# A change to a kernel

A Trainium2 kernel in Tile. Each change is traced through the code before it is run; then its result is given, and at the end why.

## The inputs

From the reference program:

~~~python
D_MODEL = 2048
BATCH = 1
SEQ = 512
DEPTH = 2
MEM_TOKENS = 256
EPS = 1e-6
ROPE_THETA = 10000.0
Q_BLOCK = 128
MLA_HEADS = D_MODEL // 256
QK_NOPE_DIM = 128
QK_ROPE_DIM = 64
QK_HEAD_DIM = QK_NOPE_DIM + QK_ROPE_DIM
V_HEAD_DIM = 128
Q_LORA_RANK = D_MODEL // 4
KV_LORA_RANK = D_MODEL // 8
MLA_WIDTH = MLA_HEADS * V_HEAD_DIM
CONV_WIDTH = D_MODEL // 4
CONV_K = 3
MEM_HEADS = 4
MEM_HEAD_DIM = D_MODEL // 16
MEM_WIDTH = MEM_HEADS * MEM_HEAD_DIM
MIX_WIDTH = MLA_WIDTH + CONV_WIDTH + MEM_WIDTH
IN_SPLITS = (Q_LORA_RANK, KV_LORA_RANK, QK_ROPE_DIM, CONV_WIDTH, CONV_WIDTH, CONV_WIDTH, MEM_WIDTH, MIX_WIDTH)
IN_COLS = Q_LORA_RANK + KV_LORA_RANK + QK_ROPE_DIM + 3 * CONV_WIDTH + MEM_WIDTH + MIX_WIDTH
kernel_name = "hybrid_mla_shortconv_memory_encoder"
_drawn_inputs = setup_inputs
def setup_inputs(seed: int = 0) -> dict:
    key = jax.random.key(seed)
    ks = jax.random.split(key, 16)
    f32 = jnp.float32
    def w(k, shape, fan_in):
        return jax.random.normal(k, shape, f32) * (fan_in ** -0.5)
    def gain(k, shape):
        return 1.0 + 0.02 * jax.random.normal(k, shape, f32)
    x = jax.random.normal(ks[0], (BATCH, SEQ, D_MODEL), f32)
    mem = jax.random.normal(ks[1], (BATCH, MEM_TOKENS, D_MODEL), f32)
    offset = jax.random.randint(ks[2], (BATCH, 1), 0, 4096, dtype=jnp.int32)
    positions = (offset + jnp.arange(SEQ, dtype=jnp.int32)[None, :]).astype(jnp.int32)
    return {
        "x": x,
        "mem": mem,
        "positions": positions,
        "pre_norm_g": gain(ks[3], (DEPTH, D_MODEL)),
        "w_in": w(ks[4], (DEPTH, D_MODEL, IN_COLS), D_MODEL),
        "q_norm_g": gain(ks[5], (DEPTH, Q_LORA_RANK)),
        "w_uq": w(ks[6], (DEPTH, Q_LORA_RANK, MLA_HEADS * QK_HEAD_DIM), Q_LORA_RANK),
        "kv_norm_g": gain(ks[7], (DEPTH, KV_LORA_RANK)),
        "w_ukv": w(ks[8], (DEPTH, KV_LORA_RANK, MLA_HEADS * (QK_NOPE_DIM + V_HEAD_DIM)), KV_LORA_RANK),
        "conv_w": w(ks[9], (DEPTH, CONV_K, CONV_WIDTH), CONV_K),
        "mem_norm_g": gain(ks[10], (DEPTH, D_MODEL)),
        "w_mk": w(ks[11], (DEPTH, D_MODEL, MEM_WIDTH), D_MODEL),
        "w_mv": w(ks[12], (DEPTH, D_MODEL, MEM_WIDTH), D_MODEL),
        "w_o": w(ks[13], (DEPTH, MIX_WIDTH, D_MODEL), MIX_WIDTH),
        "post_norm_g": gain(ks[14], (DEPTH, D_MODEL)),
    }
def setup_inputs(seed=0):
    import zlib
    import numpy as np
    out = dict(_drawn_inputs(seed))
    spreads = {}
    factors = {'q_norm_g': 8.0, 'kv_norm_g': 8.0, 'mem_norm_g': 8.0}
    for name, (base, spread) in spreads.items():
        noise = np.random.default_rng([zlib.crc32(name.encode()), seed]).standard_normal(out[name].shape)
        drawn = base * np.exp(spread * noise) if base else spread * noise
        out[name] = __import__('jax').numpy.asarray(drawn.astype(out[name].dtype))
    for name, factor in factors.items():
        out[name] = (out[name] * factor).astype(out[name].dtype)
    return out
~~~

## The kernel

This version passes the check below.

~~~python
import concourse.bass as bass
import concourse.tile as tile
from concourse import mybir
from concourse.masks import make_identity
F32 = mybir.dt.float32
F32R = mybir.dt.float32r
I32 = mybir.dt.int32
AF = mybir.ActivationFunctionType
ALU = mybir.AluOpType
AX = mybir.AxisListType
P = 128
D = 2048
S = 512
KT = D // P
NT = S // P
MT = 256
HEADS = 8
NOPE = 128
ROPE = 64
HALF = ROPE // 2
QR_ = 512
KVR = 256
EPS = 1e-6
O_Q, O_KV, O_PE = 0, 512, 768
O_GB, O_GC, O_XI, O_QM, O_G = 832, 1344, 1856, 2368, 2880
SC_MLA = 192 ** -0.5
SC_MEM = 128 ** -0.5
INV_FREQ = [
    1.0, 0.749894202, 0.562341332, 0.421696514, 0.316227764, 0.237137362, 0.177827939, 0.133352146,
    0.100000001, 0.0749894157, 0.0562341288, 0.0421696492, 0.0316227786, 0.0237137359, 0.0177827943,
    0.0133352149, 0.00999999978, 0.00749894232, 0.00562341325, 0.00421696482, 0.00316227786,
    0.00237137382, 0.00177827943, 0.00133352145, 0.00100000005, 0.000749894185, 0.000562341302,
    0.000421696488, 0.000316227786, 0.000237137385, 0.00017782794, 0.00013335215,
]
def inv_two_pi_parts(n, bits=12):
    from fractions import Fraction
    pi = Fraction(3141592653589793238462643383279502884197169399375105820974944592307816406286209, 10 ** 78)
    rest = 1 / (2 * pi)
    parts = []
    for _ in range(n):
        e = 0
        while rest * Fraction(2) ** e < 2 ** (bits - 1):
            e += 1
        m = int(rest * Fraction(2) ** e)
        part = Fraction(m) / Fraction(2) ** e
        parts.append(float(part))
        rest -= part
    return parts
MAGIC = 1.5 * 2.0 ** 23
TWO_PI = 6.283185307179586
PI_DOWN = 3.1415925
class Program:
    def __init__(self, nc, tc):
        self.nc = nc
        self.tc = tc
        self.steps = []
    def add(self, fn, descs=()):
        self.steps.append((list(descs), fn))
    def run(self, wraw, whi, wlo):
        nc = self.nc
        seq = [d for descs, _ in self.steps for d in descs]
        raws, outs = {}, {}
        state = {"dma": 0, "split": 0}
        def dma(upto):
            while state["dma"] < min(upto, len(seq)):
                c = state["dma"]
                t = wraw.tile([P, 1024], F32, tag="wr", name=f"wr{c}")
                off = 0
                for src in seq[c].srcs:
                    n = 1
                    for d in src.shape[1:]:
                        n *= d
                    dst = t[:, off:off + n]
                    if len(src.shape) == 3:
                        dst = dst.rearrange("p (a b) -> p a b", b=src.shape[2])
                    nc.sync.dma_start(dst, src)
                    off += n
                raws[c] = (t, off)
                state["dma"] += 1
        def split(upto):
            while state["split"] < min(upto, len(seq)):
                c = state["split"]
                dma(c + 1)
                t, n = raws.pop(c)
                if seq[c].alloc is None:
                    hi = whi.tile([P, 1024], F32R, tag="wh", name=f"wh{c}")
                    lo = wlo.tile([P, 1024], F32R, tag="wl", name=f"wl{c}")
                else:
                    hi, lo = seq[c].alloc(c)
                nc.scalar.copy(hi[:, :n], t[:, :n])
                nc.vector.tensor_tensor(lo[:, :n], t[:, :n], hi[:, :n].bitcast(F32), op=ALU.subtract)
                outs[c] = (hi, lo)
                state["split"] += 1
        c = 0
        for descs, fn in self.steps:
            args = []
            for k in range(len(descs)):
                split(c + 1)
                ahead = 1
                while c + ahead < len(seq) and (seq[c + ahead].early or ahead == 1):
                    ahead += 1
                dma(c + 2 + ahead - 1)
                split(c + ahead)
                args.append(outs.pop(c))
                c += 1
            fn(*args)
class Chunk:
    def __init__(self, *srcs, alloc=None, early=False):
        self.srcs = srcs
        self.alloc = alloc
        self.early = early
def encoder(tc, x, mem, positions, pre_norm_g, w_in, q_norm_g, w_uq, kv_norm_g, w_ukv, conv_w,
            mem_norm_g, w_mk, w_mv, w_o, post_norm_g, inv_freq, out):
    from contextlib import ExitStack
    nc = tc.nc
    depth = w_in.shape[0]
    pr = Program(nc, tc)
    es = ExitStack()
    def pool(name, bufs=1, **kw):
        return tc.tile_pool(name=name, bufs=bufs, reuse_waits="tile", **kw)
    const = es.enter_context(pool("const"))
    stat = es.enter_context(pool("stat", bufs=4))
    wraw = es.enter_context(pool("wraw", bufs=3))
    whi = es.enter_context(pool("whi", bufs=2))
    wlo = es.enter_context(pool("wlo", bufs=2))
    hpool = es.enter_context(pool("h"))
    big = es.enter_context(pool("big", bufs=4))
    mkv = es.enter_context(pool("mkv"))
    psA = es.enter_context(tc.tile_pool(name="psA", bufs=4, space=bass.MemoryType.PSUM))
    psS = es.enter_context(tc.tile_pool(name="psS", bufs=2, space=bass.MemoryType.PSUM))
    psM = es.enter_context(tc.tile_pool(name="psM", bufs=2, space=bass.MemoryType.PSUM))
    dram = es.enter_context(tc.tile_pool(name="dram", bufs=1, space=bass.MemoryType.DRAM))
    G = {}
    n_id, flip = [0], [0]
    def nm(s):
        n_id[0] += 1
        return f"{s}_{n_id[0]}"
    def add(*items):
        for o in items:
            if isinstance(o, tuple):
                pr.add(o[1], o[0])
            else:
                pr.add(o)
    def acc(w=512, dt=F32):
        return psA.tile([P, w], dt, tag="acc", name=nm("acc"))
    def psc(w=512, dt=F32):
        return psS.tile([P, w], dt, tag="sc", name=nm("sc"))
    def pms(w=512, dt=F32):
        return psM.tile([P, w], dt, tag="ms", name=nm("ms"))
    def ptr(dt=F32):
        flip[0] ^= 1
        return (pms if flip[0] else psc)(dt=dt)
    def small(w=1, tag="st"):
        return stat.tile([P, w], F32, tag=tag, name=nm("st"))
    def mm3(ps, a, b, first, last):
        (ah, al), (bh, bl) = a, b
        nc.tensor.matmul(ps, ah, bh, start=first, stop=False)
        nc.tensor.matmul(ps, ah, bl, start=False, stop=False)
        nc.tensor.matmul(ps, al, bh, start=False, stop=last)
    def split_to(hi, lo, src):
        nc.scalar.copy(hi, src)
        nc.vector.tensor_tensor(lo, src, hi.bitcast(F32), op=ALU.subtract)
    def rsqrt_mean(ssq, n, w=1):
        ms = small(w, "ms")
        nc.gpsimd.tensor_scalar(ms, ssq, 1.0 / n, EPS, op0=ALU.mult, op1=ALU.add)
        r = small(w, "r")
        nc.gpsimd.tensor_tensor(r, ms, G["mhalf"][:, :w], op=ALU.pow)
        return r
    def row(t, src):
        nc.scalar.dma_start(t, src.partition_broadcast(P))
    def setup():
        ident = const.tile([P, P], F32, name="ident")
        make_identity(nc, ident)
        identr = const.tile([P, P], F32R, name="identr")
        nc.vector.tensor_copy(identr, ident)
        mhalf = const.tile([P, 4], F32, name="mhalf")
        nc.gpsimd.memset(mhalf, -0.5)
        ones = const.tile([P, P], F32, name="ones")
        nc.gpsimd.memset(ones, 1.0)
        G.update(ident=ident, identr=identr, mhalf=mhalf, ones=ones)
    def tables():
        pool_ = G["ap"]
        n = NT * HALF
        scr = pool_.tile([P, 6, n], F32, tag="KH", name="ropescr")
        pi = const.tile([P, NT], I32, name="posi")
        with nc.allow_non_contiguous_dma("positions"):
            nc.scalar.dma_start(pi, positions.rearrange("o (t p) -> p (o t)", p=P))
        pf = const.tile([P, NT], F32, name="posf")
        nc.vector.tensor_copy(pf, pi)
        inv = const.tile([P, HALF], F32, name="inv")
        row(inv, inv_freq)
        ang, a2, q, f, tot, c = (scr[:, i, :] for i in range(6))
        for t in range(NT):
            nc.vector.tensor_scalar_mul(ang[:, t * HALF:(t + 1) * HALF], inv, pf[:, t:t + 1])
        a1 = pool_.tile([P, n], F32R, tag="KL", name="ra1")
        nc.vector.tensor_copy(a1, ang)
        nc.vector.tensor_tensor(a2, ang, a1.bitcast(F32), op=ALU.subtract)
        ti = pool_.tile([P, n], I32, tag="VH", name="rti")
        parts = inv_two_pi_parts(5)
        nc.vector.memset(tot, 0.0)
        terms = [(a, k) for k in range(4, -1, -1) for a in (a2, a1.bitcast(F32))]
        for a, k in terms:
            nc.vector.tensor_scalar_mul(ti, a, parts[k])
            nc.vector.scalar_tensor_tensor(f, a, parts[k], ti, op0=ALU.mult, op1=ALU.subtract)
            nc.vector.tensor_tensor(tot, tot, f, op=ALU.add)
        cos2 = const.tile([P, NT, 2, HALF], F32, name="cos2")
        sin2 = const.tile([P, NT, 2, HALF], F32, name="sin2")
        for shift, dst in ((0.0, None), (0.25, cos2)):
            src = tot
            if shift:
                nc.vector.tensor_scalar_add(q, tot, shift)
                src = q
            nc.vector.tensor_scalar(f, src, MAGIC, None, op0=ALU.add)
            nc.vector.tensor_scalar(f, f, MAGIC, None, op0=ALU.subtract)
            nc.vector.tensor_tensor(f, src, f, op=ALU.subtract)
            nc.vector.tensor_scalar_mul(f, f, TWO_PI)
            nc.vector.tensor_scalar(f, f, PI_DOWN, -PI_DOWN, op0=ALU.min, op1=ALU.max)
            nc.scalar.activation(c, f, AF.Sin)
            c3 = c.rearrange("p (t i) -> p t i", i=HALF)
            if dst is None:
                nc.vector.tensor_scalar_mul(sin2[:, :, 0, :], c3, -1.0)
                nc.vector.tensor_copy(sin2[:, :, 1, :], c3)
            else:
                nc.vector.tensor_copy(dst[:, :, 0, :], c3)
                nc.vector.tensor_copy(dst[:, :, 1, :], c3)
        G.update(cos2=cos2, sin2=sin2)
    def open_pool(key, name):
        def f():
            cm = pool(name)
            G[key + "_cm"] = cm
            G[key] = cm.__enter__()
        return f
    def close_pool(key):
        def f():
            G.pop(key + "_cm").__exit__(None, None, None)
            G.pop(key)
        return f
    def mem_begin():
        bp = G["bp"]
        G["mH"] = bp.tile([P, KT, MT], F32R, tag="mH", name=nm("mH"))
        G["mL"] = bp.tile([P, KT, MT], F32R, tag="mL", name=nm("mL"))
    def mem_chunk(l, c):
        def f():
            bp = G["bp"]
            cs = slice(c * 512, (c + 1) * 512)
            raw = bp.tile([P, 2, 512], F32, tag="x" if c % 2 else "hs", name=nm("mraw"), bufs=2)
            nc.scalar.dma_start(raw, mem[0].rearrange("(t p) c -> p t c", p=P)[:, :, cs])
            g = bp.tile([P, 512], F32, tag="mg", name=nm("mg"), bufs=2)
            row(g, mem_norm_g[l, cs])
            mg = bp.tile([P, 2, 512], F32, tag="g1" if c % 2 else "mn", name=nm("mn"))
            for t in range(2):
                nc.vector.tensor_tensor(mg[:, t, :], raw[:, t, :], g, op=ALU.mult)
            G[f"mraw{c}"] = (raw, mg)
        def b():
            raw = G[f"mraw{c}"][1]
            for q in range(2):
                ps = ptr()
                for j in range(2):
                    for t in range(2):
                        nc.tensor.transpose(ps[:, (2 * j + t) * P:(2 * j + t + 1) * P],
                                            raw[:, t, (2 * q + j) * P:(2 * q + j + 1) * P], G["ident"])
                kt = 4 * c + 2 * q
                split_to(G["mH"][:, kt:kt + 2, :], G["mL"][:, kt:kt + 2, :], ps.rearrange("p (j c) -> p j c", j=2))
        return f, b
    def mem_scale():
        mssq = const.tile([P, 2, 4], F32, name="mssq")
        for c in range(4):
            for t in range(2):
                nc.scalar.activation(psc(), G[f"mraw{c}"][0][:, t, :], AF.Square, accum_out=mssq[:, t, c:c + 1])
        ssq = const.tile([P, 2], F32, name="mssq2")
        nc.vector.tensor_reduce(ssq, mssq, axis=AX.X, op=ALU.add)
        ms = const.tile([P, 2], F32, name="mms")
        nc.gpsimd.tensor_scalar(ms, ssq, 1.0 / D, EPS, op0=ALU.mult, op1=ALU.add)
        rm = const.tile([P, 2], F32, name="rm")
        nc.gpsimd.tensor_tensor(rm, ms, G["mhalf"][:, :2], op=ALU.pow)
        rb = G["bp"].tile([P, 2, P], F32, tag="hs", name="rb", bufs=2)
        for t in range(2):
            nc.vector.tensor_scalar_mul(rb[:, t, :], G["ones"], rm[:, t:t + 1])
        G["rm"], G["rb"] = rm, rb
    def mem_scale_row():
        rrow = const.tile([P, MT], F32, name="rrow")
        ps = psc()
        for t in range(2):
            nc.tensor.matmul(ps[:, t * P:(t + 1) * P], G["rb"][:, t, :], G["ident"], start=True, stop=True)
        nc.scalar.copy(rrow, ps[:, :MT])
        G["rrow"] = rrow
    def pair_desc(w, col, kg, n=256):
        return Chunk(w[kg * 512:(kg + 1) * 512, col:col + n].rearrange("(a p) c -> p a c", p=P))
    def row_desc(w, col, kp, n=512, **kw):
        return Chunk(w[kp * 256:(kp + 1) * 256, col:col + n].rearrange("(a p) c -> p a c", p=P), **kw)
    def mem_proj(l):
        def kstep(pair, kg):
            def f(ch):
                hi, lo = (a.rearrange("p (j c) -> p j c", j=4) for a in ch)
                if kg == 0:
                    G[f"ma{pair}"] = [acc(), acc()]
                a = G[f"ma{pair}"]
                for i in range(2):
                    for j in range(4):
                        kt = 4 * kg + j
                        mm3(a[i][:, :MT],
                            (hi[:, j, i * P:(i + 1) * P], lo[:, j, i * P:(i + 1) * P]),
                            (G["mH"][:, kt, :], G["mL"][:, kt, :]), kt == 0, kt == KT - 1)
                if kg == 3:
                    if pair == 0:
                        G["mkf"] = mkv.tile([P, 4, MT], F32, tag="mkf", name=nm("mkf"))
                    for i in range(2):
                        nc.vector.tensor_tensor(G["mkf"][:, 2 * pair + i, :], a[i][:, :MT], G["rrow"], op=ALU.mult)
            return f
        def vstep(kp):
            def f(ch):
                hi, lo = (a.rearrange("p (j c) -> p j c", j=2) for a in ch)
                if kp == 0:
                    G["ma0"] = [acc(), acc()]
                a = G["ma0"]
                for t in range(2):
                    for j in range(2):
                        kt = 2 * kp + j
                        sl = slice(t * P, (t + 1) * P)
                        mm3(a[t], (G["mH"][:, kt, sl], G["mL"][:, kt, sl]),
                            (hi[:, j, :], lo[:, j, :]), kt == 0, kt == KT - 1)
                if kp == 7:
                    G["mvf"] = mkv.tile([P, 2, 512], F32, tag="mvf", name=nm("mvf"))
                    for t in range(2):
                        nc.scalar.activation(G["mvf"][:, t, :], a[t], AF.Copy, scale=G["rm"][:, t:t + 1])
            return f
        steps = []
        for kg in range(4):
            for pair in range(2):
                steps.append(([pair_desc(w_mk[l], pair * 256, kg)], kstep(pair, kg)))
        for kp in range(8):
            steps.append(([row_desc(w_mv[l], 0, kp)], vstep(kp)))
        return steps
    def alloc_h():
        G["h"] = [(hpool.tile([P, 4, S], F32R, tag=f"hH{g}", name=nm("hH")),
                   hpool.tile([P, 4, S], F32R, tag=f"hL{g}", name=nm("hL"))) for g in range(4)]
    def norm_tile(t, xt, l):
        bp = G["bp"]
        n = bp.tile([P, D], F32, tag="hs", name=nm("hs"), bufs=2)
        ssq = small()
        nc.scalar.activation(n, xt, AF.Square, accum_out=ssq)
        r = rsqrt_mean(ssq, D)
        nc.vector.scalar_tensor_tensor(n, xt, r, G["g1row"], op0=ALU.mult, op1=ALU.mult)
        return n
    def transpose_half(t, n, half):
        for q in (2 * half, 2 * half + 1):
            ps = ptr()
            for j in range(4):
                kt = 4 * q + j
                nc.tensor.transpose(ps[:, j * P:(j + 1) * P], n[:, kt * P:(kt + 1) * P], G["ident"])
            p3 = ps.rearrange("p (j c) -> p j c", j=4)
            split_to(G["h"][q][0][:, :, t * P:(t + 1) * P], G["h"][q][1][:, :, t * P:(t + 1) * P], p3)
    def load_g1(l):
        def f():
            G["g1row"] = G["bp"].tile([P, D], F32, tag="g1", name=nm("g1row"))
            row(G["g1row"], pre_norm_g[l])
        return f
    def first_norm(t):
        def f():
            xt = G["bp"].tile([P, D], F32, tag="x", name=nm("x"), bufs=2)
            nc.scalar.dma_start(xt, x[0, t * P:(t + 1) * P, :])
            G[f"hs{t}"] = norm_tile(t, xt, 0)
        return f
    def trans(t):
        return [lambda: transpose_half(t, G[f"hs{t}"], 0), lambda: transpose_half(t, G.pop(f"hs{t}"), 1)]
    def hs_kt(kt, sl=slice(None)):
        hH, hL = G["h"][kt // 4]
        return hH[:, kt % 4, sl], hL[:, kt % 4, sl]
    def latents(l):
        def lat_step(kp, w):
            def f(ch):
                hi, lo = (a[:, :2 * w].rearrange("p (j c) -> p j c", j=2) for a in ch)
                if kp == 0:
                    G["la"] = [acc() for _ in range(NT)]
                for t in range(NT):
                    for j in range(2):
                        kt = 2 * kp + j
                        mm3(G["la"][t][:, :w], hs_kt(kt, slice(t * P, (t + 1) * P)),
                            (hi[:, j, :], lo[:, j, :]), kt == 0, kt == KT - 1)
            return f
        def normalise(views, n, grow):
            ssq = small(NT, "ssq4")
            jt = G["ap"].tile([P, n], F32, tag="P", name=nm("junk"), bufs=2)
            for t, v in enumerate(views):
                nc.scalar.activation(jt, v, AF.Square, accum_out=ssq[:, t:t + 1])
            r = rsqrt_mean(ssq, n, NT)
            for t, v in enumerate(views):
                nc.vector.scalar_tensor_tensor(v, v, r[:, t:t + 1], grow, op0=ALU.mult, op1=ALU.mult)
        def transpose_latent(views, n, tag):
            ap = G["ap"]
            k = n // P
            cH = ap.tile([P, k, S], F32R, tag=tag + "H", name=nm("cH"))
            cL = ap.tile([P, k, S], F32R, tag=tag + "L", name=nm("cL"))
            for j in range(k):
                ps = ptr()
                for t in range(NT):
                    nc.tensor.transpose(ps[:, t * P:(t + 1) * P], views[t][:, j * P:(j + 1) * P], G["ident"])
                split_to(cH[:, j, :], cL[:, j, :], ps)
            G[tag] = (cH, cL)
        def kv_a():
            ap = G["ap"]
            grow = ap.tile([P, KVR], F32, tag="PTL", name=nm("kvg"))
            row(grow, kv_norm_g[l])
            raw = ap.tile([P, NT, KVR], F32, tag="KH", name=nm("kvraw"))
            kp = ap.tile([P, NT, 2, HALF], F32, tag="VH", name=nm("kpraw"))
            for t in range(NT):
                nc.scalar.copy(raw[:, t, :], G["la"][t][:, :KVR])
                nc.scalar.copy(kp[:, t], G["la"][t][:, KVR:KVR + ROPE].rearrange("p (s i) -> p s i", s=2))
            st["kv"] = [raw[:, t, :] for t in range(NT)]
            normalise(st["kv"], KVR, grow)
            scr = ap.tile([P, 2, NT, 2, HALF], F32, tag="PTH", name=nm("kps"))
            m1, m2 = scr[:, 0], scr[:, 1]
            nc.vector.tensor_tensor(m1, kp, G["cos2"], op=ALU.mult)
            nc.vector.tensor_tensor(m2[:, :, 0, :], kp[:, :, 1, :], G["sin2"][:, :, 0, :], op=ALU.mult)
            nc.vector.tensor_tensor(m2[:, :, 1, :], kp[:, :, 0, :], G["sin2"][:, :, 1, :], op=ALU.mult)
            nc.vector.tensor_tensor(m1, m1, m2, op=ALU.add)
            krA = ap.tile([P, NT, 2, ROPE], F32R, tag="qs", name=nm("krA"), bufs=2)
            krB = ap.tile([P, NT, 2, ROPE], F32R, tag="qs", name=nm("krB"), bufs=2)
            kr = m1.rearrange("p t s i -> p t (s i)")
            for d in range(2):
                nc.scalar.copy(krA[:, :, d, :], kr)
                nc.vector.tensor_tensor(krB[:, :, d, :], kr, krA[:, :, d, :].bitcast(F32), op=ALU.subtract)
            st["kr"] = (krA, krB)
        def kv_b():
            transpose_latent(st["kv"], KVR, "ckv")
            for key, src in zip(("KA", "KB"), st["kr"]):
                ps = ptr(dt=F32R)
                for t in range(NT):
                    nc.tensor.transpose(ps[:, t * P:(t + 1) * P],
                                        src[:, t].rearrange("p d i -> p (d i)"), G["identr"])
                G[key] = G["ap"].tile([P, S], F32R, tag=key, name=nm(key))
                nc.scalar.copy(G[key], ps.bitcast(F32))
        def q_a():
            ap = G["ap"]
            grow = ap.tile([P, QR_], F32, tag="VL", name=nm("qg"))
            row(grow, q_norm_g[l])
            raw = [ap.tile([P, NT // 2, QR_], F32, tag=tg, name=nm("qraw")) for tg in ("QH", "QL")]
            st["q"] = [raw[t // 2][:, t % 2, :] for t in range(NT)]
            for t in range(NT):
                nc.scalar.copy(st["q"][t], G["la"][t])
            normalise(st["q"], QR_, grow)
        def q_b():
            transpose_latent(st["q"], QR_, "cq")
        st = {}
        kv = [([row_desc(w_in[l], O_KV, kp, KVR + ROPE)], lat_step(kp, KVR + ROPE)) for kp in range(8)]
        q = [([row_desc(w_in[l], O_Q, kp)], lat_step(kp, QR_)) for kp in range(8)]
        add(*q, q_a, *kv[:4], q_b, *kv[4:], kv_a)
        return kv_b
    def q_rope_steps(l, grp):
        wl = w_uq[l].rearrange("(a p) (h c) -> p a h c", p=P, c=NOPE + ROPE)
        desc = Chunk(*[wl[:, a, grp * 4:grp * 4 + 4, NOPE:] for a in range(4)])
        st = {}
        def products(ch):
            hi, lo = (a.rearrange("p (j c) -> p j c", j=4) for a in ch)
            cH, cL = G["cq"]
            G["QR"] = G["ap"].tile([P, 4, S], F32R, tag="QR", name=nm("QR"))
            banks = [psc(), psc()]
            ps = [banks[t // 2][:, (t % 2) * 256:(t % 2 + 1) * 256] for t in range(NT)]
            for t in range(NT):
                sl = slice(t * P, (t + 1) * P)
                for j in range(4):
                    mm3(ps[t], (cH[:, j, sl], cL[:, j, sl]), (hi[:, j, :], lo[:, j, :]), j == 0, j == 3)
            for t in range(NT):
                q4 = ps[t].rearrange("p (h s i) -> p h s i", h=4, s=2)
                scr = G["ap"].tile([P, 2, 4, 2, HALF], F32, tag="P", name=nm("rscr"), bufs=2)
                m1, m2 = scr[:, 0], scr[:, 1]
                cos, sin = G["cos2"][:, t], G["sin2"][:, t]
                for s in range(2):
                    nc.vector.tensor_tensor(m1[:, :, s, :], q4[:, :, s, :],
                                            cos[:, s:s + 1, :].broadcast_to([P, 4, HALF]), op=ALU.mult)
                    nc.vector.tensor_tensor(m2[:, :, s, :], q4[:, :, 1 - s, :],
                                            sin[:, s:s + 1, :].broadcast_to([P, 4, HALF]), op=ALU.mult)
                nc.vector.tensor_tensor(m1, m1, m2, op=ALU.add)
                st[t] = scr
        def turn(t):
            def g():
                ap = G["ap"]
                qs = ap.tile([P, 4, 2, ROPE], F32R, tag="qs", name=nm("qs"), bufs=2)
                mr = st.pop(t)[:, 0].rearrange("p h s i -> p h (s i)")
                split_to(qs[:, :, 0, :], qs[:, :, 1, :], mr)
                pt = pms(dt=F32R)
                for h in range(4):
                    nc.tensor.transpose(pt[:, h * P:(h + 1) * P],
                                        qs[:, h].rearrange("p s i -> p (s i)"), G["identr"])
                nc.scalar.copy(G["QR"][:, :, t * P:(t + 1) * P], pt.bitcast(F32).rearrange("p (h c) -> p h c", h=4))
            return g
        return [([desc], products)] + [turn(t) for t in range(NT)]
    def qkv_steps(l, pair):
        wl = w_uq[l].rearrange("(a p) (h c) -> p a h c", p=P, c=NOPE + ROPE)
        qdesc = Chunk(*[wl[:, :, 2 * pair + i, :NOPE] for i in range(2)])
        kdesc = Chunk(w_ukv[l].rearrange("(a p) c -> p a c", p=P)[:, :, pair * 512:(pair + 1) * 512])
        def fq(i):
            def g(*ch):
                ap = G["ap"]
                if ch:
                    G["qw"] = ch[0]
                    G["Q"] = tuple(ap.tile([P, 2, S], F32R, tag=tg, name=nm(tg)) for tg in ("QH", "QL"))
                hi, lo = (a[:, i * 512:(i + 1) * 512].rearrange("p (j c) -> p j c", j=4) for a in G["qw"])
                cH, cL = G["cq"]
                ps = psc()
                for j in range(4):
                    mm3(ps, (hi[:, j, :], lo[:, j, :]), (cH[:, j, :], cL[:, j, :]), j == 0, j == 3)
                split_to(G["Q"][0][:, i, :], G["Q"][1][:, i, :], ps)
            return g
        def fk(i):
            def g(*ch):
                ap = G["ap"]
                if ch:
                    G["kw"] = tuple(a.rearrange("p (j c) -> p j c", j=2) for a in ch[0])
                    G["K"] = tuple(ap.tile([P, 2, S], F32R, tag=tg, name=nm(tg)) for tg in ("KH", "KL"))
                hi, lo = G["kw"]
                cH, cL = G["ckv"]
                ps = psc()
                for j in range(2):
                    mm3(ps, (hi[:, j, i * 256:i * 256 + P], lo[:, j, i * 256:i * 256 + P]),
                        (cH[:, j, :], cL[:, j, :]), j == 0, j == 1)
                split_to(G["K"][0][:, i, :], G["K"][1][:, i, :], ps)
            return g
        def fv(b):
            def g():
                ap = G["ap"]
                if b == 0:
                    G["V"] = tuple(ap.tile([P, NT, 256], F32R, tag=tg, name=nm(tg)) for tg in ("VH", "VL"))
                hi, lo = (a.rearrange("p j (h c) -> p j h c", h=2)[:, :, :, NOPE:] for a in G["kw"])
                cH, cL = G["ckv"]
                ps = pms()
                for i in range(2):
                    sl = slice((2 * b + i) * P, (2 * b + i + 1) * P)
                    for j in range(2):
                        mm3(ps[:, i * 256:(i + 1) * 256].rearrange("p (h c) -> p h c", h=2),
                            (cH[:, j, sl], cL[:, j, sl]), (hi[:, j], lo[:, j]), j == 0, j == 1)
                p3 = ps.rearrange("p (i c) -> p i c", i=2)
                split_to(G["V"][0][:, 2 * b:2 * b + 2, :], G["V"][1][:, 2 * b:2 * b + 2, :], p3)
            return g
        return [([qdesc], fq(0)), ([], fq(1)), ([kdesc], fk(0)), ([], fk(1)), ([], fv(0)), ([], fv(1))]
    def mem_kv_steps(l, pair):
        def f():
            ap = G["ap"]
            G["K"] = tuple(ap.tile([P, 2, MT], F32R, tag=tg, name=nm(tg)) for tg in ("KH", "KL"))
            G["V"] = tuple(ap.tile([P, 2, 256], F32R, tag=tg, name=nm(tg)) for tg in ("VH", "VL"))
            split_to(G["K"][0], G["K"][1], G["mkf"][:, 2 * pair:2 * pair + 2, :])
            split_to(G["V"][0], G["V"][1], G["mvf"][:, :, pair * 256:(pair + 1) * 256])
            G["Q"] = G["Qm"][pair]
        return [f]
    def head_steps(j, i, rope_i, keys, scale):
        kts = keys // P
        st = {}
        def score(t):
            def g():
                ap = G["ap"]
                QH, QL = G["Q"]
                KH, KL = G["K"]
                sl = slice(t * P, (t + 1) * P)
                ps = psc()[:, :keys]
                mm3(ps, (QH[:, i, sl], QL[:, i, sl]), (KH[:, i, :], KL[:, i, :]), True, rope_i is None)
                if rope_i is not None:
                    q = G["QR"][:, rope_i, sl]
                    nc.tensor.matmul(ps, q, G["KA"], start=False, stop=False)
                    nc.tensor.matmul(ps, q, G["KB"], start=False, stop=True)
                nmax = small(1, "nm")
                nc.vector.tensor_reduce(nmax, ps, axis=AX.X, op=ALU.max, negate=True)
                nb = small(1, "nb")
                nc.vector.tensor_scalar_mul(nb, nmax, scale)
                pt = ap.tile([P, keys], F32, tag="P", name=nm("P"), bufs=2)
                tot = small(1, "tot")
                nc.scalar.activation(pt, ps, AF.Exp, bias=nb, scale=scale, accum_out=tot)
                rec = small(1, "rec")
                nc.vector.reciprocal(rec, tot)
                nc.vector.tensor_scalar_mul(pt, pt, rec)
                st[t] = pt
            return g
        def trans(t):
            def g():
                ap = G["ap"]
                if t % 2 == 0:
                    st["PT"] = tuple(ap.tile([P, kts, 256], F32R, tag=tg, name=nm(tg)) for tg in ("PTH", "PTL"))
                pt = st.pop(t)
                ps = pms()[:, :keys]
                for k in range(kts):
                    nc.tensor.transpose(ps[:, k * P:(k + 1) * P], pt[:, k * P:(k + 1) * P], G["ident"])
                sl = slice((t % 2) * P, (t % 2 + 1) * P)
                split_to(st["PT"][0][:, :, sl], st["PT"][1][:, :, sl], ps.rearrange("p (k c) -> p k c", k=kts))
            return g
        def av(b):
            def g():
                if b == 0:
                    st["o"] = acc()
                VH, VL = G["V"]
                PH, PL = st["PT"]
                ds = slice(i * P, (i + 1) * P)
                for k in range(kts):
                    mm3(st["o"][:, b * 256:(b + 1) * 256], (VH[:, k, ds], VL[:, k, ds]),
                        (PH[:, k, :], PL[:, k, :]), k == 0, k == kts - 1)
                if b == 1:
                    y = G["y"][j]
                    nc.vector.tensor_tensor(y, st["o"], y, op=ALU.mult)
            return g
        return {"S": [score(t) for t in range(NT)], "T": [trans(t) for t in range(NT)], "A": [av(b) for b in range(2)]}
    def feature_pair(l, col, evac):
        out_ = []
        st = {}
        def step(kg):
            def f(ch):
                hi, lo = (a.rearrange("p (j c) -> p j c", j=4) for a in ch)
                if kg == 0:
                    st["a"] = [acc(), acc()]
                for i in range(2):
                    for j in range(4):
                        kt = 4 * kg + j
                        mm3(st["a"][i], (hi[:, j, i * P:(i + 1) * P], lo[:, j, i * P:(i + 1) * P]),
                            hs_kt(kt), kt == 0, kt == KT - 1)
                if kg == 3:
                    for i in range(2):
                        evac(i, st["a"][i])
            return f
        for kg in range(4):
            out_.append(([pair_desc(w_in[l], col, kg)], step(kg)))
        return out_
    def gate_pair(l, p):
        def evac(i, ps):
            j = 2 * p + i
            if 8 <= j < 12:
                s = G["ap"].tile([P, S], F32, tag="P", name=nm("sg"), bufs=2)
                nc.scalar.activation(s, ps, AF.Silu)
                nc.vector.tensor_tensor(G["y"][j], G["y"][j], s, op=ALU.mult)
            else:
                nc.scalar.activation(G["y"][j], ps, AF.Silu)
        return feature_pair(l, O_G + p * 256, evac)
    def qmem_pair(l, p):
        def evac(i, ps):
            if i == 0:
                G.setdefault("Qm", {})[p] = tuple(
                    G["ap"].tile([P, 2, S], F32R, tag=tg, name=nm(tg)) for tg in ("QH", "QL"))
            split_to(G["Qm"][p][0][:, i, :], G["Qm"][p][1][:, i, :], ps)
        return feature_pair(l, O_QM + p * 256, evac)
    def conv_pairs(l, p):
        st = {}
        def ev_gc(i, ps):
            nc.scalar.copy(G["y"][8 + 2 * p + i], ps)
        def ev_xi(i, ps):
            if i == 0:
                st["u"] = G["ap"].tile([P, 2, S + 2], F32, tag="u", name=nm("u"))
                nc.gpsimd.memset(st["u"][:, :, 0:1], 0.0)
                nc.gpsimd.memset(st["u"][:, :, S + 1:S + 2], 0.0)
            c = 2 * p + i
            y, u, w = G["y"][8 + c], st["u"], G["cw"]
            nc.vector.tensor_tensor(u[:, i, 1:S + 1], ps, y, op=ALU.mult)
            nc.vector.tensor_scalar_mul(y, u[:, i, 0:S], w[:, 0, c:c + 1])
            for k in (1, 2):
                nc.vector.scalar_tensor_tensor(y, u[:, i, k:k + S], w[:, k, c:c + 1], y, op0=ALU.mult, op1=ALU.add)
        def ev_gb(i, ps):
            y = G["y"][8 + 2 * p + i]
            nc.vector.tensor_tensor(y, ps, y, op=ALU.mult)
        return (feature_pair(l, O_GC + p * 256, ev_gc) + feature_pair(l, O_XI + p * 256, ev_xi)
                + feature_pair(l, O_GB + p * 256, ev_gb))
    def start_mix(l):
        def f():
            G["big"] = [big.tile([P, 4, S], F32, tag="big", name=nm("y")) for _ in range(4)]
            G["y"] = [G["big"][j // 4][:, j % 4, :] for j in range(16)]
            cw = const.tile([P, 3, 4], F32, tag=f"cw{l}", name=f"cw{l}")
            with nc.allow_non_contiguous_dma("conv taps"):
                for k in range(3):
                    nc.scalar.dma_start(cw[:, k, :], conv_w[l, k].rearrange("(c p) -> p c", p=P))
            G["cw"] = cw
        return f
    def mixer(l, kv_b):
        feats = []
        for p in range(4):
            feats += gate_pair(l, p)
        feats += conv_pairs(l, 0) + conv_pairs(l, 1)
        feats += gate_pair(l, 4)[:4]
        feats += qmem_pair(l, 0) + gate_pair(l, 6) + qmem_pair(l, 1) + gate_pair(l, 7) + gate_pair(l, 5)
        slots = [[] for _ in range(len(feats))]
        slots[1] += [kv_b]
        def project(pair, s0):
            qkv = qkv_steps(l, pair)
            r = q_rope_steps(l, pair // 2) if pair % 2 == 0 else []
            slots[s0] += r[:1]
            slots[s0 + 1] += qkv[:2] + r[1:3]
            slots[s0 + 2] += r[3:]
            slots[s0 + 3] += qkv[2:]
        def heads(a, b, s0):
            for h, k in ((a, s0), (b, s0 + 4)):
                slots[k] += h["S"][0:2]
                slots[k + 1] += h["T"][0:2]
                slots[k + 2] += h["A"][0:1] + h["S"][2:4]
                slots[k + 3] += h["T"][2:4]
                slots[k + 4] += h["A"][1:2]
        project(0, 0)
        base = 5
        for pair in range(4):
            hd = [head_steps(2 * pair + i, i, (2 * pair + i) % 4, S, SC_MLA) for i in range(2)]
            heads(*hd, base)
            if pair < 3:
                project(pair + 1, base + 7)
            base += 11
        for pair, base in ((0, 48), (1, 56)):
            slots[base - 1] += mem_kv_steps(l, pair)
            for i, k in ((0, base), (1, base + 3)):
                h = head_steps(12 + 2 * pair + i, i, None, MT, SC_MEM)
                slots[k] += h["S"][0:2]
                slots[k + 1] += h["T"][0:2] + h["S"][2:4]
                slots[k + 2] += h["A"][0:1]
                slots[k + 3] += h["T"][2:4]
                slots[k + 4] += h["A"][1:2]
        for f, sl in zip(feats, slots):
            add(f, *sl)
    KORDER = [4, 5, 0, 1, 2, 3, 6, 7]
    def split_y():
        G["yT"] = {}
        tiles = [(hpool.tile([P, 4, S], F32R, tag=f"hH{g}", name=nm("yH")),
                  hpool.tile([P, 4, S], F32R, tag=f"hL{g}", name=nm("yL"))) for g in range(4)]
        for n, kp in enumerate(KORDER):
            for i in range(2):
                kt = 2 * kp + i
                H, L = tiles[n // 2]
                s = (n % 2) * 2 + i
                split_to(H[:, s, :], L[:, s, :], G["y"][kt])
                G["yT"][kt] = (H[:, s, :], L[:, s, :])
    def out_proj(l):
        st = {}
        last = l == depth - 1
        hold = 8 if last else 3
        def products(ch, kp, t, first, final):
            hi, lo = (a.rearrange("p (j c) -> p j c", j=2) for a in ch)
            sl = slice(t * P, (t + 1) * P)
            for j in range(2):
                yH, yL = G["yT"][2 * kp + j]
                mm3(st["a"][t], (yH[:, sl], yL[:, sl]), (hi[:, j, :], lo[:, j, :]),
                    first and j == 0, final and j == 1)
        def evac(cg, t):
            cs = slice(cg * 512, (cg + 1) * 512)
            nc.scalar.activation(psc(), st["a"][t], AF.Square, accum_out=st["ssq"][t][:, cg:cg + 1])
            nc.vector.tensor_tensor(st["og"][t][:, cs], st["a"][t], st[f"g{cg}"], op=ALU.mult)
        def gain(cg):
            st[f"g{cg}"] = G["bp"].tile([P, 512], F32, tag="g2", name=nm("g2"), bufs=2)
            row(st[f"g{cg}"], post_norm_g[l, cg * 512:(cg + 1) * 512])
        def step(cg, n):
            def f(ch):
                if cg == 0 and n == 0:
                    gain(0)
                if cg < 3 and n == 1:
                    gain(cg + 1)
                if n == 0:
                    st["a"] = [acc() for _ in range(NT)]
                    if cg == 0:
                        st["og"] = [big.tile([P, D], F32, tag="big", name=nm("og")) for _ in range(NT)]
                        st["ssq"] = [small(4, f"ssqo{t}") for t in range(NT)]
                for t in range(NT):
                    products(ch, KORDER[n], t, n == 0, n == 7)
                if n == 7:
                    for t in range(NT):
                        evac(cg, t)
            return f
        def final(*chs):
            if hold == 8:
                st["a"] = [acc() for _ in range(NT)]
            for t in range(NT):
                for n, ch in zip(range(8 - hold, 8), chs):
                    products(ch, KORDER[n], t, n == 0, n == 7)
                evac(3, t)
                residual(l, st, t)
        def held(n):
            if last:
                if n < 6:
                    return lambda c: tuple(
                        G["bp"].tile([P, 1024], F32R, tag=f"fin{k}{n}", name=f"fin{k}{n}") for k in "hl")
                return None
            if n == 7:
                return lambda c: tuple(mkv.tile([P, 1024], F32R, tag=tg, name=nm("wx")) for tg in ("mkf", "mvf"))
            return None
        steps = []
        for cg in range(4):
            for n in range(8 if cg < 3 else 8 - hold):
                steps.append(([row_desc(w_o[l], cg * 512, KORDER[n])], step(cg, n)))
        steps.append(([row_desc(w_o[l], 3 * 512, KORDER[n], alloc=held(n), early=last) for n in range(8 - hold, 8)],
                      final))
        return steps
    def residual_begin(l):
        def f():
            if l == depth - 1:
                G["src"], G["dst"] = G["dst"], out[0]
            else:
                load_g1(l + 1)()
                G["src"], G["dst"] = x[0], dram.tile([S, D], F32, name=nm("xs"))
        return f
    def residual(l, st, t):
        last = l == depth - 1
        rows = slice(t * P, (t + 1) * P)
        xt = G["bp"].tile([P, D], F32, tag="x", name=nm("xr"), bufs=2)
        nc.scalar.dma_start(xt, G["src"][rows, :])
        tot = small(1, "tot2")
        nc.vector.tensor_reduce(tot, st["ssq"][t], axis=AX.X, op=ALU.add)
        r = rsqrt_mean(tot, D)
        w = 512 if last else D
        for c in range(0, D, w):
            cs = slice(c, c + w)
            nc.vector.scalar_tensor_tensor(xt[:, cs], st["og"][t][:, cs], r, xt[:, cs], op0=ALU.mult, op1=ALU.add)
            nc.sync.dma_start(G["dst"][rows, cs], xt[:, cs])
        if not last:
            G[f"hs{t}"] = norm_tile(t, xt, l + 1)
    add(setup, open_pool("bp", "bp0"), mem_begin)
    ms = mem_proj(0)
    mc = [mem_chunk(0, c) for c in range(4)]
    nt, tr = [first_norm(t) for t in range(NT)], [trans(t) for t in range(NT)]
    t_ = [h for t in tr for h in t]
    add(mc[0][0], mc[1][0], mc[0][1], ms[0], mc[1][1], mc[2][0], ms[1], mc[2][1], mc[3][0], ms[2], ms[3],
        mc[3][1], ms[4], mem_scale, load_g1(0), alloc_h, nt[0], ms[5], mem_scale_row, ms[6], nt[1], ms[7],
        t_[0], ms[8], t_[1], nt[2], ms[9], t_[2], ms[10], t_[3], nt[3], ms[11], t_[4], ms[12], t_[5], ms[13],
        t_[6], ms[14], t_[7], ms[15], close_pool("bp"))
    for l in range(depth):
        add(open_pool("ap", f"ap{l}"))
        if l == 0:
            add(tables)
        add(start_mix(l))
        mixer(l, latents(l))
        add(close_pool("ap"), open_pool("bp", f"bp{l + 1}"), split_y)
        os_ = out_proj(l)
        if l + 1 < depth:
            add(mem_begin)
            mc = [mem_chunk(l + 1, c) for c in range(4)]
            for k, o in enumerate(os_[:-1]):
                if k % 5 == 2 and k // 5 < 4:
                    add(mc[k // 5][0])
                if k % 5 == 4 and k // 5 < 4:
                    add(mc[k // 5][1])
                if k == 22:
                    add(residual_begin(l))
                add(o)
            ms = mem_proj(l + 1)
            add(os_[-1], alloc_h, *ms[:3], t_[0], ms[3], t_[1], *ms[4:6], t_[2], ms[6], t_[3], *ms[7:10],
                t_[4], ms[10], t_[5], *ms[11:13], t_[6], ms[13], t_[7], *ms[14:])
        else:
            add(*os_[:-8], residual_begin(l), *os_[-8:])
        add(close_pool("bp"))
    with tc.manual_schedule(engines={mybir.EngineType.PE}):
        pr.run(wraw, whi, wlo)
    es.close()
_INS = ["x", "mem", "positions", "pre_norm_g", "w_in", "q_norm_g", "w_uq", "kv_norm_g", "w_ukv", "conv_w",
        "mem_norm_g", "w_mk", "w_mv", "w_o", "post_norm_g"]
def kernel(**inputs):
    import numpy as np
    import concourse.bacc as bacc
    from concourse.bass_utils import run_bass_kernel_spmd
    nc = bacc.Bacc("TRN2", target_bir_lowering=False, num_devices=1, dynamic_dma_scratch_size=1024)
    arrays, args = {}, []
    named = [(n, np.ascontiguousarray(inputs[n])) for n in _INS]
    named.append(("inv_freq", np.array(INV_FREQ, np.float32)))
    for name, a in named:
        arrays[f"in_{name}_dram"] = a
        args.append(nc.dram_tensor(f"in_{name}_dram", a.shape, mybir.dt.from_np(a.dtype), kind="ExternalInput").ap())
    args.append(nc.dram_tensor("out_0_dram", (1, S, D), F32, kind="ExternalOutput").ap())
    with tile.TileContext(nc) as tc:
        encoder(tc, *args)
    r = run_bass_kernel_spmd(nc, [arrays], core_ids=[0])
    return r.results[0]["out_0_dram"]
~~~

## The check

Each version is built for the chip and then run in the instruction-level simulator with its race detector on. The run must end, and the outputs must be finite and agree with the reference within bounds. A version can fail by a data race, a semaphore race, a deadlock, NaN or inf, wrong values, a read of memory that it has not written, or a refusal by the build. The simulator fills memory that was never written with NaN and refuses most reads of bytes that still belong to an earlier tile. Tile gives a tile its slot at its first write; tiles of one tag take their slots in the order in which the code first writes them, while other ready work may be reordered; a deadlock over slots is found when the kernel is built.

## Change 1, to the kernel above

~~~diff
--- before.py
+++ after.py
@@ -414,15 +414,14 @@
             nc.vector.tensor_tensor(m2[:, :, 0, :], kp[:, :, 1, :], G["sin2"][:, :, 0, :], op=ALU.mult)
             nc.vector.tensor_tensor(m2[:, :, 1, :], kp[:, :, 0, :], G["sin2"][:, :, 1, :], op=ALU.mult)
             nc.vector.tensor_tensor(m1, m1, m2, op=ALU.add)
-            krA = ap.tile([P, NT, 2, ROPE], F32R, tag="qs", name=nm("krA"), bufs=2)
-            krB = ap.tile([P, NT, 2, ROPE], F32R, tag="qs", name=nm("krB"), bufs=2)
+            krs = ap.tile([P, 2, NT, 2, ROPE], F32R, tag="KL", name=nm("krs"))
+            krA, krB = krs[:, 0], krs[:, 1]
             kr = m1.rearrange("p t s i -> p t (s i)")
             for d in range(2):
                 nc.scalar.copy(krA[:, :, d, :], kr)
                 nc.vector.tensor_tensor(krB[:, :, d, :], kr, krA[:, :, d, :].bitcast(F32), op=ALU.subtract)
             st["kr"] = (krA, krB)
         def kv_b():
-            transpose_latent(st["kv"], KVR, "ckv")
             for key, src in zip(("KA", "KB"), st["kr"]):
                 ps = ptr(dt=F32R)
                 for t in range(NT):
@@ -445,7 +444,7 @@
         kv = [([row_desc(w_in[l], O_KV, kp, KVR + ROPE)], lat_step(kp, KVR + ROPE)) for kp in range(8)]
         q = [([row_desc(w_in[l], O_Q, kp)], lat_step(kp, QR_)) for kp in range(8)]
         add(*q, q_a, *kv[:4], q_b, *kv[4:], kv_a)
-        return kv_b
+        return (lambda: transpose_latent(st["kv"], KVR, "ckv")), kv_b
     def q_rope_steps(l, grp):
         wl = w_uq[l].rearrange("(a p) (h c) -> p a h c", p=P, c=NOPE + ROPE)
         desc = Chunk(*[wl[:, a, grp * 4:grp * 4 + 4, NOPE:] for a in range(4)])
@@ -671,14 +670,15 @@
         feats += gate_pair(l, 4)[:4]
         feats += qmem_pair(l, 0) + gate_pair(l, 6) + qmem_pair(l, 1) + gate_pair(l, 7) + gate_pair(l, 5)
         slots = [[] for _ in range(len(feats))]
-        slots[1] += [kv_b]
-        def project(pair, s0):
+        slots[2] += [kv_b[0]]
+        slots[3] += [kv_b[1]]
+        def project(pair, s0, late=0):
             qkv = qkv_steps(l, pair)
             r = q_rope_steps(l, pair // 2) if pair % 2 == 0 else []
             slots[s0] += r[:1]
             slots[s0 + 1] += qkv[:2] + r[1:3]
             slots[s0 + 2] += r[3:]
-            slots[s0 + 3] += qkv[2:]
+            slots[s0 + 3 + late] += qkv[2:]
         def heads(a, b, s0):
             for h, k in ((a, s0), (b, s0 + 4)):
                 slots[k] += h["S"][0:2]
@@ -686,8 +686,8 @@
                 slots[k + 2] += h["A"][0:1] + h["S"][2:4]
                 slots[k + 3] += h["T"][2:4]
                 slots[k + 4] += h["A"][1:2]
-        project(0, 0)
-        base = 5
+        project(0, 0, 1)
+        base = 6
         for pair in range(4):
             hd = [head_steps(2 * pair + i, i, (2 * pair + i) % 4, S, SC_MLA) for i in range(2)]
             heads(*hd, base)
~~~

### Trace

1. The diff, hunk by hunk.
 - Hunk 1: `krA` and `krB` leave tag "qs" (bufs=2) and become two views of one tile `krs`, tag "KL" (bufs=1).
 - Hunk 2: `kv_b` loses its `transpose_latent` call. `latents` now returns a pair of callables.
 - Hunk 3: the pair runs in slots 2 and 3 instead of slot 1. `project` gains `late`, which moves `qkv[2:]` later.
 - Hunk 4: `project(0, 0, 1)` puts `qkv[2:]` of pair 0 in slot 4, and `base` starts at 6 instead of 5. This shifts every MLA head step and later projection by one slot.

2. Shape and space of `krs`. [P, 2, 4, 2, 64] F32R has 1024 elements, 4096 bytes per partition. The K tile in that tag, `[P, 2, S]`, is also 2·512·4 = 4096 bytes, so the slot does not grow. Tag "qs" still holds `[P, 4, 2, ROPE]`, 2048 bytes each. No space is added.

3. Views. `krs[:, 0]` gives [P, NT, 2, ROPE], the old shape of `krA`. `krA[:, :, d, :]` is [P, 4, 64], matching `kr`, and `src[:, t].rearrange("p d i -> p (d i)")` gives [P, 128]. The same kind of indexing is used on `scr[:, 0]`. Each element is written for d = 0 and 1: `nc.scalar.copy` fills the A half and the vector subtract the B half. Both halves are complete before the transposes, and both are written as F32R, which the transpose with `identr` needs.

4. Who else holds "KL"? In layer 0 `ra1` takes it in `tables`; its last reader is the `terms` loop, before any latents. In both layers `krs` is next, in `kv_a`. After it comes `G["K"]` in `fk(0)`. Could `fk(0)` claim the slot before the key-rope transposes? Those run in slot 3 (`slots[3] += [kv_b[1]]`), while `qkv[2:]` sits in slot 0+3+1 = 4. On PE's fixed program order the transposes precede `fk`'s matmuls, and the first K write waits for their completion. With `late=0` the order inside slot 3 would still have been kv_b first; slot 4 only adds distance.

5. "KH" holds `kvraw` (4·256·4 = 4096 bytes), read through `st["kv"]` by `transpose_latent`, now in slot 2. Steps between `kv_a` and there: feats 0 to 2, `products` (QR, P), `fq(0)`, `fq(1)` (QH, QL), `turn(0)`, `turn(1)` (qs). None asks for KH. Its next claimant is `fk(0)` in slot 4, so the latents survive.

6. Other scratch from `kv_a`: `kpraw` (VH), `kvg` (PTL) and `kps` (PTH) are all read last inside `kv_a`, because `kr` is a view of `m1` and is consumed by the split loop. The slots come free for V in slot 4 and PT in slot 7.

7. First reads of the moved results. `ckvH/ckvL` are written in slot 2; the first readers are `fk(0)` and `fv(0)` in slot 4. `KA/KB` are written in slot 3; the first reader is `score(0)` in slot 6. `products` in slot 0 and `fq` in slot 1 read only `cq`, which `q_b` made during the latents. Nothing reads a missing G key.

8. Closures. The lambda reads `st["kv"]` when run; `st` is the dictionary in `latents`, and `kv_a` fills it earlier. Both list entries are plain callables, so `add` handles them; `kv_b[0]` and `kv_b[1]` index the returned tuple.

9. Can the rope scratch deadlock? `products` makes four "P" tiles over two slots. Tile 2 needs tile 0 released by `turn(0)`'s split, which uses ACT and DVE and writes "qs". The second psc bank is released only after t = 2 and 3 are read. Before the change, qs was also held by `krA/krB` until the slot 1 transposes; now both qs slots are free, so the splits of turns 0 and 1 wait on no PE work. That removes a dependence. Only PE is under `manual_schedule`, so ready ACT and DVE work can pass the waiting rope products.

10. PSUM in slots 2 and 3: each kv part calls `ptr()` twice, once pms and once psc. Earlier pms tiles empty into QR, earlier psc tiles into Q or, for the slot 0 rope products, into the "P" scratch. Q's slots were freed by `q_b`'s transposes, and QR is free. The ckv and KA/KB destinations are fresh. Every evacuation can complete.

11. Weight chunks. Moving `kdesc` one slot reorders it behind feat 4's chunk; `seq` is built from the same step list, so indices agree. `G["kw"]` is used by `fk(0)`, `fk(1)`, `fv(0)`, `fv(1)` with no chunk-bearing step between, and whi/wlo with bufs=2 cover the current chunk and the next.

12. Shifted heads. Bases are 6, 17, 28, 39. First pair: head 0 has S at 6 and 8, T at 7 and 9, A at 8 and 10; head 1 starts at 10. In slot 10, A of head 0 is appended before S of head 1. `project(1, 13)` writes Q at 14 and K/V at 16; the last score is at 12 and the last `av` at 14. Middle, pair 1: `project(2, 24)` replaces QR at 24, while the last old score is at 23. Later pairs keep the same spacing.

13. Does the last pair collide with memory attention? Base 39, head b at 43: scores at 43 and 45, T at 44 and 46, A at 45 and 47. `qmem_pair(l, 0)` is feats 44 to 47; its `evac` takes QH/QL at feat 47, after the last Q reader at 45. Slot 47 now holds both the final `av(1)` and `mem_kv_steps`. The heads loop runs first and the memory loop appends later, so `VH, VL = G["V"]` still fetches the MLA V, and the new V waits for that product. The one-slot slack is used up but not exceeded.

14. "P" at gate pair 4: its `sg` tiles come at feat 43. Head a's T(2), T(3) are now at 42 and head b's S starts in slot 43 after the feat. No PT source is outstanding there, easier than before.

15. psA has four banks. Each MLA head's `o` lives two slots: 8–10, 12–14, 19–21, 23–25, 30–32, 34–36, 41–43, 45–47. With a feature pair's two banks, at most one new pair begins within a span, after the old one evacuates: three live at most. Gates y[0..7] finish at feat 15; head 0 needs y[0] at 10 (ready at 3), head 1 y[1] at 14 (ready at 3), head 2 y[2] at 21. The largest slot index stays 63 of 64.

16. Weighing: no fault was found. The riskiest new access is the final MLA `av(1)` sharing slot 47 with `mem_kv_steps`; append order closes it. Next is `krs` in "KL", closed by `slots[3] += [kv_b[1]]` ahead of slot 4. The version is expected to build, finish and give the same values.

Verdict before the run: it passes the check (chance of passing: 91 in 100).

### Result

The version passed the check.

## Why change 1 passed

A near version deadlocked:

~~~text
DeadlockException: Deadlock detected!
Tile u_407_3833 (needed by I-3834, InstMemset from kernel.py::642) is waiting for a slot of tag 'u' of pool 'ap0' (bufs=1); all of that tag's slots are held by u_294_2948.
Tile qs_133_1630 (needed by I-1631, InstTensorCopy from kernel.py::161) is waiting for a slot of tag 'qs' of pool 'ap0' (bufs=2); all of that tag's slots are held by krA_118_1442, krB_119_1443.
Tile rscr_127_1550 (needed by I-1551, InstTensorTensor from kernel.py::468) is waiting for a slot of tag 'P' of pool 'ap0' (bufs=2); all of that tag's slots are held by rscr_125_1538, rscr_126_1544.
[cut]
~~~

From that version to this one:

~~~diff
--- before.py
+++ after.py
@@ -415,6 +415,6 @@
             nc.vector.tensor_tensor(m2[:, :, 1, :], kp[:, :, 0, :], G["sin2"][:, :, 1, :], op=ALU.mult)
             nc.vector.tensor_tensor(m1, m1, m2, op=ALU.add)
-            krA = ap.tile([P, NT, 2, ROPE], F32R, tag="qs", name=nm("krA"), bufs=2)
-            krB = ap.tile([P, NT, 2, ROPE], F32R, tag="qs", name=nm("krB"), bufs=2)
+            krs = ap.tile([P, 2, NT, 2, ROPE], F32R, tag="KL", name=nm("krs"))
+            krA, krB = krs[:, 0], krs[:, 1]
             kr = m1.rearrange("p t s i -> p t (s i)")
             for d in range(2):
~~~

The place most likely to break is `turn(0)` in slot 1. It must claim tag "qs" while the key-rope halves still wait for their transposes, now in slot 3. The line that keeps it right is `krs = ap.tile([P, 2, NT, 2, ROPE], F32R, tag="KL", name=nm("krs"))`: the halves hold no "qs" slot. The next claimant of "KL" is `fk(0)` in slot 4, after `slots[3] += [kv_b[1]]`.

The near version differs only there. Its message shows qs_133_1630 waiting while krA_118_1442 and krB_119_1443 hold both "qs" slots. Their readers are PE transposes in slot 3. PE order is fixed by `manual_schedule`, and those transposes stand behind `turn(0)`'s, which need the "qs" tile. rscr_127_1550 waits for the same reason: rscr_125_1538 is released by `turn(0)`'s split, which cannot write. The second score bank is emptied only after those later rope products. The "u" line is likely stalled behind this.

The deciding rule comes from the code and the message: when all of a tag's slots are held, at least one release must not lie, on the fixed PE order, behind PE work that needs the claimant's tile. In the earlier passing kernel, "qs" was safe because `slots[1] += [kv_b]` put the transposes before the turns.

On a chip. No chip run of this version is shown, and a pass in the simulator leaves that open.

The trace in hindsight. The forecast was right. Step 9 decided it: with both "qs" slots free, the splits of turns 0 and 1 wait on no PE work later than the slot 0 products. Step 4 closed the other half by placing the transposes in slot 3 and `fk(0)` in slot 4. Step 1 has one wrong label: the removal of the `transpose_latent` call from `kv_b` stands in the first hunk of the diff, not the second. The words "wait on no PE work" in step 9 leave out the slot 0 matmuls that feed the rope products. Step 16 ranked `av(1)` beside `mem_kv_steps` above `krs`, though the near run shows the tag of the key-rope halves carrying the risk. The pass settles, in the simulator, the doubts over slot 47, the accumulator banks and the reordered weight chunks. No step rested on left-out lines.

To carry over. When a reader is moved later in a fixed PE order, list every claimant of its tiles' tag that now comes before it and whose tile is needed by PE work ahead of the reader, and check that the tag still has a free slot or that the tiles sit in a tag claimed only afterwards.
